# A change to a kernel

A Trainium2 kernel in raw Bass. Each change is traced through the code before it is run; then its result is given, and at the end why.

## The inputs

From the reference program:

~~~python
D_MODEL = 1024
BATCH = 1
SEQ = 1024
DEPTH = 1
DEC_BATCH = 8
DEC_SEQ = 1
PAST_LEN = 8192
PAGE_SIZE = 128
D_MIX = D_MODEL
D_CONV = D_MIX // 2
D_RET = D_MIX - D_CONV
RET_HEADS = 4
RET_HD = D_RET // RET_HEADS
CONV_WIDTH = 31
CONV_BUF = CONV_WIDTH - 1
RET_CHUNK = 128
ROPE_BASE = 10000.0
N_EXPERTS = 64
TOP_K = 6
N_GROUPS = 8
TOPK_GROUPS = 4
D_EXPERT = D_MODEL // 4
D_SHARED = D_EXPERT
ROUTED_SCALE = 2.5
MOE_BLOCK = 128
EPS = 1e-6
D_IN = 2 * D_CONV + 4 * D_RET
kernel_name = 'hybrid_conv_retention_moe_step'
F32 = jnp.float32
_drawn_inputs = setup_inputs
def setup_inputs(seed: int = 0) -> dict:
    key = jax.random.key(seed)
    ks = jax.random.split(key, 32)
    nrm = jax.random.normal
    D = D_MODEL
    return {
        'x_prompt': nrm(ks[0], (BATCH, SEQ, D), F32),
        'x_sample': nrm(ks[1], (DEC_BATCH, DEC_SEQ, D), F32),
        'c_prompt': nrm(ks[2], (BATCH, D), F32),
        'c_sample': nrm(ks[3], (DEC_BATCH, D), F32),
        'state_conv': 0.5 * nrm(ks[4], (DEPTH, DEC_BATCH, CONV_BUF, D_CONV), F32),
        'state_ret': 4.0 * nrm(ks[5], (DEPTH, DEC_BATCH, RET_HEADS, RET_HD, RET_HD), F32),
        'w_ada': 0.5 * D ** -0.5 * nrm(ks[6], (DEPTH, D, 6 * D), F32),
        'b_ada': 0.02 * nrm(ks[7], (DEPTH, 6 * D), F32),
        'g_mix': 1.0 + 0.02 * nrm(ks[8], (DEPTH, D), F32),
        'g_ffn': 1.0 + 0.02 * nrm(ks[9], (DEPTH, D), F32),
        'w_in': D ** -0.5 * nrm(ks[10], (DEPTH, D, D_IN), F32),
        'conv_w': CONV_WIDTH ** -0.5 * nrm(ks[11], (DEPTH, CONV_WIDTH, D_CONV), F32),
        'conv_b': 0.02 * nrm(ks[12], (DEPTH, D_CONV), F32),
        'conv_norm_g': 1.0 + 0.02 * nrm(ks[13], (DEPTH, D_CONV), F32),
        'conv_norm_b': 0.02 * nrm(ks[14], (DEPTH, D_CONV), F32),
        'ret_norm_g': 1.0 + 0.02 * nrm(ks[15], (DEPTH, D_RET), F32),
        'ret_norm_b': 0.02 * nrm(ks[16], (DEPTH, D_RET), F32),
        'w_out': D_MIX ** -0.5 * nrm(ks[17], (DEPTH, D_MIX, D), F32),
        'w_router': D ** -0.5 * nrm(ks[18], (DEPTH, D, N_EXPERTS), F32),
        'router_bias': 0.01 * nrm(ks[19], (DEPTH, N_EXPERTS), F32),
        'w1': D ** -0.5 * nrm(ks[20], (DEPTH, N_EXPERTS, D, D_EXPERT), F32),
        'w3': D ** -0.5 * nrm(ks[21], (DEPTH, N_EXPERTS, D, D_EXPERT), F32),
        'w2': D_EXPERT ** -0.5 * nrm(ks[22], (DEPTH, N_EXPERTS, D_EXPERT, D), F32),
        'ws1': D ** -0.5 * nrm(ks[23], (DEPTH, D, D_SHARED), F32),
        'ws3': D ** -0.5 * nrm(ks[24], (DEPTH, D, D_SHARED), F32),
        'ws2': D_SHARED ** -0.5 * nrm(ks[25], (DEPTH, D_SHARED, D), F32),
        'g_final': 1.0 + 0.02 * nrm(ks[26], (D,), F32),
    }
def setup_inputs(seed=0):
    import zlib
    import numpy as np
    out = dict(_drawn_inputs(seed))
    spreads = {}
    factors = {'g_mix': 2.864,
     'conv_norm_g': 4.073,
     'conv_norm_b': 6.124,
     'ret_norm_b': 5.031,
     'g_final': 7.669,
     'conv_b': 3.279,
     'ret_norm_g': 2.783}
    for name, (base, spread) in spreads.items():
        noise = np.random.default_rng([zlib.crc32(name.encode()), seed]).standard_normal(out[name].shape)
        drawn = base * np.exp(spread * noise) if base else spread * noise
        out[name] = __import__('jax').numpy.asarray(drawn.astype(out[name].dtype))
    for name, factor in factors.items():
        out[name] = (out[name] * factor).astype(out[name].dtype)
    return out
~~~

## The kernel

This version passes the check below. Parts that the changes do not touch are left out, as marked.

~~~python
import math
import numpy as np
import concourse.bass as bass
import concourse.mybir as mybir
from concourse.alu_op_type import AluOpType as ALU
from contextlib import ExitStack
P = 128
D = 1024
KT = D // P
SEQ, NS = 1024, 8
TP = SEQ // P
NT = TP + 1
ROWS = NT * P
DC, DR, H, HD = 512, 512, 4, 128
# ... lines 15 to 17 left out
NE, NG, PER, TOPG, TOPK = 64, 8, 8, 4, 6
DE = 256
FT = DE // P
EPS = 1e-6
BIG = 1e30
TOKENS = SEQ + NS
RANKS = (10, 8, 7, 7, 6, 6, 6, 6, 6, 5, 5, 5, 5, 5, 5, 5) + (4,) * 10 + (3,) * 19 + (2,) * 12 + (1,) * 7
RING = 4
def groups():
    rest = [[x for x in range(NE) if RANKS[x] % 4 == r] for r in range(4)]
    made = [[x] for x in rest[0]]
    for big, small in ((3, 1), (2, 2)):
        while len(rest[big]) > (big == small) and rest[small]:
            made.append([rest[big].pop(0), rest[small].pop()])
    while rest[3]:
        made.append([rest[3].pop(0) for _ in range(min(4, len(rest[3])))])
    assert not rest[1] and not rest[2]
    return made
def units_of(group):
    return -(-sum(RANKS[x] for x in group) // 4)
def even_order(made):
    pace = sum(units_of(x) for x in made) / NE
    order, units, experts = [], 0, 0
    while made:
        best = min(made, key=lambda x: abs(units + units_of(x) - pace * (experts + len(x))))
        made.remove(best)
# ... lines 44 to 50 stand in the diff
    own = [(LINE.index(x), q) for x in group for q in range(RANKS[x])]
    own += [(own[-1][0], own[-1][1] + 1 + q) for q in range(-len(own) % 4)]
# ... lines 53 to 59 stand in the diff
NX = NU
EVEN, ODD = (NX + 1) // 2, NX // 2
LAST = tuple(max(n // 4 for n, (x, _) in enumerate(QUARTERS) if x == s) for s in range(NE))
SLOT, FREE, free = [], [], [-1] * (RING + 1)
for s in range(NE):
    r = min(range(RING + (s < NE - 8)), key=lambda x: free[x])
    SLOT.append(r)
# ... lines 67 to 72 stand in the diff
SW = D * NS // P
WE = KT * 2 * DE + FT * D
LAST_COLS = 2 * P + NS
GROUP = 3
EARLY = 3
SHARED_AT = (-1,) * EARLY + tuple(8 + 6 * n for n in range(NT - EARLY))
F32, BF16, I32 = mybir.dt.float32, mybir.dt.bfloat16, mybir.dt.int32
ACT = mybir.ActivationFunctionType
AX = mybir.AxisListType
GA, GB, GQ, GK, GV, GG = range(6)
class Steps:
    def __init__(self, eng, sem):
        self.eng, self.sem, self.base, self.k = eng, sem, 0, 0
    def add(self, ins):
        ins.then_inc(self.sem, 1)
        self.k += 1
    def link(self, ins):
        self.add(ins)
        self.eng.wait_ge(self.sem, self.base + self.k)
    def at(self, base):
        self.base, self.k = base, 0
def build(nc, t, out):
    with ExitStack() as ctx:
# ... lines 96 to 113 left out
        h2T_ready, router_done, score_ready, topk_done, cvec_in, cvec_ready, glu_last_out = (
            sem(n) for n in "h2T_ready router_done score_ready topk_done cvec_in cvec_ready glu_last_out".split())
        newconv_out, newret_out, s0_in, sconv_in, s_pe, s_act, s_dve, s_rows_stored = (
            sem(n) for n in "newconv_out newret_out s0_in sconv_in s_pe s_act s_dve s_rows_stored".split())
        h2T_stored, sh_w1_in, sh_up, sh_silu, sh_hid, sh_downs, sh_copied = (
            sem(n) for n in "h2T_stored sh_w1_in sh_up sh_silu sh_hid sh_downs sh_copied".split())
        sh_in, sh_stored = ([sem(f"{n}{g}") for g in range(2)] for n in ("sh_in", "sh_stored"))
        (S_U0, S_U1, S_POSED, S_CROSS, S_SUM1, S_SUM2, S_RET_POSED, S_WOUT, S_SSQ_SUM, S_H2_POSED, S_ROUTER) = range(1, 12)
        (S_GLU, S_ROT, S_TAPS, S_CONV, S_CROSSED, S_GN_VAR, S_CEN, S_RET, S_CNORM, S_GATED, S_X2, S_H2) = range(1, 13)
        (S_SIG, S_VG, S_QT, S_GN_STD, S_SQ, S_STD, S_CATB, S_CATA1, S_CATA2, S_CATA3, S_CATA, S_SSQ, S_STD2, S_H2T, S_SCORE) = range(1, 16)
        vmask_ready, state_mm, state_upd, disp_in, pos_done, table_filled, spare_in = (
            sem(n) for n in "vmask_ready state_mm state_upd disp_in pos_done table_filled spare_in".split())
        dest_ready, slots_out, slot_in, slot_posed, slot_ready, rank_ready, rank_posed, line_ready, shw_in = (
            sem(n) for n in "dest_ready slots_out slot_in slot_posed slot_ready rank_ready rank_posed line_ready shw_in".split())
        xgT_ready, rounds_posed, h_done, silu_ready, hid_ready, hid_posed, hidT_ready, y_done, y_evac = (
            sem(n) for n in "xgT_ready rounds_posed h_done silu_ready hid_ready hid_posed hidT_ready y_done y_evac".split())
        x3_ready, fin_ssq, fin_std, dve_step, pool_step = (
            sem(n) for n in "x3_ready fin_ssq fin_std dve_step pool_step".split())
        pool_free, sp_free, x2_in, sample_in, x3s_ready, sample_ready = (
            sem(n) for n in "pool_free sp_free x2_in sample_in x3s_ready sample_ready".split())
# ... lines 134 to 141 stand in the diff
        fin_ready, fin_stored = sem("fin_ready"), sem("fin_stored")
        more_in, more_ready, rounds_known = sem("more_in"), sem("more_ready"), sem("rounds_known")
        gathered, scattered = ([sem(f"{n}{r}") for r in range(2)] for n in ("gathered", "scattered"))
        def scratch(name, shape, dt=F32):
            return nc.dram_tensor(name, shape, dt, kind="Internal").ap()
        mod_rows = scratch("mod_rows", (1 + NS, 6 * D))
        x2_rows_s = scratch("x2_rows_s", (NS, D))
        h2_rows = scratch("h2_rows", (TOKENS, D))
        acc_rows = scratch("acc_rows", (2 * TABLE, D))
        list_tab = scratch("list_tab", (NE * LCAP, 2))
        h2T_rows = scratch("h2T_rows", ((TP - 2) * P, D))
        shared_rows = scratch("shared_rows", (TOKENS, D))
        W = sb("W", [P, KT * 3072 + KT * D])
        ada_w = [W[:, 24576 + 2048 * r:26624 + 2048 * r].rearrange("p (k n) -> p k n", k=2) for r in range(4)]
        w_in = W[:, 0:KT * 3072].rearrange("p (k n) -> p k n", k=KT)
        w_out = W[:, KT * 3072:KT * 4096].rearrange("p (k n) -> p k n", k=KT)
        w_heads = W[:, 0:KT * 3072].rearrange("p (k g h d) -> p k g h d", k=KT, g=6, h=H)
        kept = W[:, 3 * WE:4 * WE]
        S0 = kept[:, 0:4096].rearrange("p (b h e) -> p b h e", b=NS, h=H)
        vmask = kept[:, 4096:5120].rearrange("p (b e) -> p b e", b=NS)
        qk_s = kept[:, 5120:5376].rearrange("p (x z d) -> p x z d", x=2, z=2)
        q_s, k_s = kept[:, 5120:5248], kept[:, 5248:5376]
        same_b, sc_s = kept[:, 5376:5504], kept[:, 5504:5568]
        mid = W[:, 2 * WE:3 * WE]
        cbuf = mid[:, 0:992].rearrange("p (c b w) -> p c b w", c=CT, b=NS)
        cprod = mid[:, 1024:2016].rearrange("p (c b w) -> p c b w", c=CT, b=NS)
        junk_s = mid[:, 1024:1280]
        cross_all = mid[:, 2048:3072].rearrange("p (b e) -> p b e", b=NS)
        rot_s, h2_s = mid[:, 3072:3328].rearrange("p (x z d) -> p x z d", x=2, z=2), mid[:, 3072:3328]
        sig_s, glu_s, v_s, sg_s, o_s, part_s = (mid[:, 3328 + 128 * x:3456 + 128 * x] for x in range(6))
        gret_s = mid[:, 4096:4352]
        qT_s = mid[:, 4352:4480]
        cv_s, sq_s = (mid[:, 4480 + 32 * x:4512 + 32 * x].rearrange("p (c b) -> p c b", c=CT) for x in range(2))
        bn_s, mv_s, gstd_s, qk_c = mid[:, 4544:4550], mid[:, 4550:4552], mid[:, 4552:4553], mid[:, 4553:4554]
        ssq_s, std_s, rstd_s = (mid[:, 4554 + x:4555 + x] for x in range(3))
        own_row = mid[:, 4560:4560 + NS]
        cat_s = mid[:, 4608:4864].rearrange("p (k b) -> p k b", k=KT)
        xs, gates_s, As, Bs = (mid[:, 5120 + 256 * x:5376 + 256 * x] for x in range(4))
        shw = W[:, 0:WE]
        ring = [W[:, WE * (r + 1):WE * (r + 2)] for r in (3, 1, 0, 2)] + [shw]
        assert RING == 4
        QW = D // 4
# ... lines 184 to 194 stand in the diff
        rows_c = sb("rows_c", [P, 11])
        q_dec, k_dec, s_dec = rows_c[:, 0:4], rows_c[:, 4:8], rows_c[:, 8:9]
        lt = sb("lt", [P, NG, NG])
        tri = sb("tri", [P, P])
        counts = sb("counts", [P, NE])
        pick_s = sb("pick_s", [P, NE])
        toks = sb("toks", [P, NT])
        list_val = sb("list_val", [P, TOPK, 2])
        list_row = sb("list_row", [P, 8], I32)
        dcol = sb("dcol", [P, 3 + ROUNDS])
        ones64 = sb("ones64", [P, NE])
        w_rt = sb("w_rt", [P, KT, NE])
        bias_r = sb("bias_r", [P, NE])
        mods = sb("mods", [P, 5, D])
        A_m, B_m, gt_m, A_f, B_f = (mods[:, v, :] for v in range(5))
        gret = sb("gret", [P, 2, DR])
        ada_aux = mods[:, 3:5, :].rearrange("p v n -> p (v n)").rearrange("p (v n) -> p v n", v=8)
        ada_bias, ada_gain = ada_aux[:, 0:6, :], ada_aux[:, 6:8, :]
        ada_part = [gret[:, s // 2, 256 * (s % 2):256 * (s % 2) + 256] for s in range(4)]
        cvec = sb("cvec", [P, 12])
# ... lines 215 to 233 left out
        S = sb("S", [P, H, HD])
# ... lines 235 to 249 left out
        slot_cur = tok_cur[:, 1, 0:1]
# ... lines 251 to 262 left out
        U = [ctx.enter_context(nc.psum_tensor(f"U{i}", [P, 512], F32)) for i in range(2)]
        X = ctx.enter_context(nc.psum_tensor("X", [P, D], F32))
        T0 = ctx.enter_context(nc.psum_tensor("T0", [P, 512], F32))
        R = ctx.enter_context(nc.psum_tensor("R", [P, D], F32))
# ... lines 267 to 274 left out
        sh_h2T = [W[:, WE + GROUP * D * g:WE + GROUP * D * (g + 1)].rearrange("p (t k n) -> p t k n", t=GROUP, k=KT) for g in range(2)]
# ... lines 276 to 279 left out
        xgs, y_sbs = (xg_b, x_t[:, :]), (y_sb[:, :], y_sb_b)
# ... lines 281 to 309 left out
        x2_s, gt_s, g_s = (gret[:, 0, SW * x:SW * x + SW] for x in range(3))
        same_row = maskT[:, 0, :]
        VECTOR = (1, 0, 2, 3, 4, 5)
# ... lines 313 to 317 left out
        def scores_of(m):
            if isinstance(m, int):
                return sc_2[:, m % 2, :]
            return sc_2[:, bass.ds((m + 4) % 2, 1), :].rearrange("p a e -> p (a e)")
# ... lines 322 to 325 left out
        def in_pieces(rows):
            return rows.rearrange("b (c n) -> (b c) n", n=SW)
        def sh_width(g):
            return LAST_COLS if g == 2 else GROUP * P
# ... lines 330 to 335 left out
        def _(sp):
            def load_ada(p):
# ... lines 338 to 340 left out
                sp.dma_start(ada_w[r], t["w_ada"][0][256 * k:256 * k + 256, D * v:D * v + D].rearrange(
                    "(k p) n -> p k n", p=P)).then_inc(ada_in[r], 16)
            def store_mod(x):
                sp.wait_ge(mod_ready, x + 1)
                for j in range(4):
                    at = D * VECTOR[x] + 256 * j
                    sp.dma_start(mod_rows[:, at:at + 256], ada_part[x % 4][32 * j:32 * j + 9, :]).then_inc(mod_stored, 16)
# ... lines 348 to 352 left out
            for j in range(4):
                cols = slice(256 * j, 256 * j + 256)
                rows = t["b_ada"].rearrange("a (v n) -> a v n", v=6)[0:1, :, cols]
                sp.dma_start(ada_bias[32 * j:32 * j + 32], rows.to_broadcast([32, 6, 256])).then_inc(bada_in, 16)
                for x, name in enumerate(("g_mix", "g_ffn")):
# ... lines 358 to 361 left out
            for n, name in enumerate(("conv_b", "conv_norm_g", "conv_norm_b")):
                sp.dma_start(cvrow[4 * n:4 * n + 4, :], t[name][0].rearrange("(c p) -> c p", p=P)).then_inc(cvec_in, 16)
            sp.dma_start(cv[0:CW, :, :], t["conv_w"][0].rearrange("w (c p) -> w c p", p=P)).then_inc(cvec_in, 16)
            for x, g in enumerate(ORDER):
                sp.dma_start(w_in[:, :, 512 * g:512 * g + 512],
                             t["w_in"][0][:, 512 * g:512 * g + 512].rearrange("(k p) n -> p k n", p=P)).then_inc(win_in[x], 16)
# ... lines 368 to 374 left out
            def load_next(i):
# ... lines 376 to 378 left out
                else:
                    sp.dma_start(x_t[:, :], t["x_prompt"][0][bass.ds((i + 1) * P, P), :]).then_inc(x_in, 16)
            def load_rope(i):
                sp.wait_ge(k_rot, i + 1)
                sp.dma_start(rope[:, :, :], t["rope"][bass.ds((i + 1) * P, P)]).then_inc(rope_in, 16)
            def store_route(m):
                sp.wait_ge(x2_ready, m + 1)
                sp.dma_start(acc_rows[bass.ds(m * P, P), :], xr[:, :]).then_inc(x2_stored, 16)
                sp.wait_ge(h2_ready, m + 1)
                sp.dma_start(h2_rows[bass.ds(m * P, P), :], xr[:, :]).then_inc(h2_stored, 16)
            def load_residual(j):
# ... lines 390 to 394 left out
                sp.dma_start(xr[:, :], t["x_prompt"][0][bass.ds(j * P, P), :]).then_inc(xr_in, 16)
# ... lines 396 to 418 left out
            def store_h2T(m):
                sp.wait_ge(h2T_ready, m + 1)
                sp.dma_start(h2T_rows[bass.ds(m * P, P), :], cat[:, :, :].rearrange("p k n -> p (k n)")).then_inc(h2T_stored, 16)
            sp.dma_start(acc_rows[SEQ:TABLE, :], t["zeros"]).then_inc(spare_in, 16)
            with sp.Fori(2, TP - 1) as i:
                sp.dma_start(acc_rows[bass.ds(i * 2 * P + TABLE - 4 * P, 2 * P), :], t["zeros"]).then_inc(spare_in, 16)
# ... lines 425 to 441 left out
            def pieces(rows):
                return [(slice(32 * j, 32 * j + NS), rows[:, QW * j:QW * j + QW]) for j in range(4)]
# ... lines 444 to 446 left out
            def load_group(g):
                sp.wait_ge(h2T_stored, 16 * (TP - 2))
                for x in range(GROUP):
                    at = (GROUP * g + x) * P
                    sp.dma_start(sh_h2T[g][:, x, :, :].rearrange("p k n -> p (k n)"), h2T_rows[at:at + P, :]).then_inc(sh_in[g], 16)
# ... lines 452 to 460 left out
            sp.dma_start(acc_rows[(TP - 2) * P:(TP - 1) * P, :], xr[:, :]).then_inc(x2_stored, 16)
# ... lines 462 to 466 left out
            for o, m in ((gates_s, 2), (As, 4), (Bs, 3)):
                for rows, piece in pieces(mod_rows[1:9, D * m:D * m + D]):
                    sp.dma_start(o[rows, :], piece).then_inc(smod_in, 16)
            load_group(1)
            load_residual(TP - 1)
            def load_up(e, r, x):
                sp.dma_start(ring[r][:, KT * DE * x:KT * DE * (x + 1)], t[("w1", "w3")[x]][0][bass.ds(e, 1)].rearrange(
                    "a (p k) n -> p (a k n)", p=P)).then_inc(ring_in[r], 16)
            def load_down(e, r):
                sp.dma_start(ring[r][:, KT * 2 * DE:],
                             t["w2"][0][bass.ds(e, 1)].rearrange("a (p f) n -> p (a f n)", p=P)).then_inc(ring_in[r], 16)
# ... lines 478 to 489 left out
            for rows, piece in pieces(x2_rows_s):
                sp.dma_start(piece, xs[rows, :]).then_inc(s_rows_stored, 16)
            sp.wait_ge(s_dve, S_H2)
            for rows, piece in pieces(h2_rows[SEQ:TOKENS, :]):
                sp.dma_start(piece, h2_s[rows, :]).then_inc(s_rows_stored, 16)
# ... lines 495 to 507 left out
            def load_in_line(s):
# ... lines 509 to 511 left out
                load_up(e, SLOT[s], 0)
                load_up(e, SLOT[s], 1)
                if FREE[s] >= 0:
                    sp.wait_ge(y_done, FREE[s] + 1)
                load_down(e, SLOT[s])
# ... lines 517 to 528 left out
            for s in range(4, NE):
                if s == SLOT.index(RING):
                    sp.wait_ge(sh_up, 12)
                load_in_line(s)
            rounds = sp.value_load(rounds_i, min_val=0, max_val=ROUNDS)
            with sp.Fori(0, ROUNDS) as rd:
                with sp.If(rd < rounds):
                    with sp.Fori(0, NE) as s:
                        b = rd * NE + s
                        sp.wait_ge(scattered[1], 16 * ODD)
                        sp.wait_ge(scattered[0], 16 * EVEN + 16 * b)
                        sp.sem_inc(sp_free, 1)
                        sp.wait_ge(y_done, NX + b)
                        sp.sem_inc(sp_free, 1)
                        e = sp.value_load(line_i[0:1, bass.ds(s, 1)], min_val=0, max_val=NE - 1)
                        c = sp.value_load(caps_i[0:1, bass.ds(s, 1)], min_val=0, max_val=max(CAPS))
                        rows = list_tab[bass.ds(e * LCAP + c + rd * P, P), :]
                        sp.dma_start(more, rows).then_inc(more_in, 16)
                        for i in range(4):
                            sp.dma_start(more_tok[32 * i:32 * i + 32], rows.rearrange("(q t) a -> t q a", q=4)).then_inc(more_in, 16)
                        load_expert(e, 0)
            sp.wait_ge(x2_in, 16)
            for n in range(2):
                sp.wait_ge(sh_stored[n], 16 * ((NT + 1 - n) // 2))
# ... lines 553 to 558 stand in the diff
                rows = slice(b * P // NS, (b + 1) * P // NS)
                sp.dma_start(gt_s[rows], in_pieces(mod_rows[1 + b:2 + b, 5 * D:6 * D])).then_inc(sample_in, 16)
                sp.dma_start(g_s[rows], t["g_final"].rearrange("(c n) -> c n", n=SW)).then_inc(sample_in, 16)
# ... lines 562 to 573 stand in the diff
            sp.wait_ge(sample_ready, 1)
            sp.dma_start(in_pieces(out["y_sample"][:, 0, :]), acc_s).then_inc(fin_stored, 16)
            sp.wait_ge(fin_stored, 16 * NT)
            sp.wait_ge(glu_last_out, 16)
            sp.wait_ge(newconv_out, 16 * (1 + CT))
        @block.tensor
        def _(pe):
            mm, tr = nc.tensor.matmul, nc.tensor.transpose
            pe.wait_ge(start_act, 1)
            for k in range(KT):
                last = tr(X[:, 16 * k:16 * k + 9], xr[0:9, P * k:P * k + P], ident[0:9, 0:9])
            last.then_inc(start_pe, 1)
            pe.wait_ge(start_act, 2)
            def ada_pair(p):
                x, k2, r = p // 4, p % 4, p % 4
                pe.wait_ge(ada_in[r], 16 * (p // 4 + 1))
                if k2 == 0 and x > 1:
                    pe.wait_ge(mod_ready, x - 1)
                for k in range(2):
                    for j in range(4):
                        last = mm(R[32 * j:32 * j + 32, 512 * (x % 2):512 * (x % 2) + 256], cT[:, 2 * k2 + k, :],
# ... lines 595 to 618 left out
            def project(i, g, done, free, n):
                pe.wait_ge(free, n)
                if isinstance(i, int) and i == 0:
                    pe.wait_ge(win_in[ORDER.index(g)], 16)
# ... lines 623 to 639 left out
            def state_product(n):
                half, h = n // H, n % H
                rows = slice(32 * h, 32 * h + NS)
                pe.wait_ge(state_upd, floor(n - 1))
                mm(R[:, 512 * (n % 2):512 * (n % 2) + 512], k_s[rows, :], vmask[rows, 4 * half:4 * half + 4, :],
                   start=True, stop=True).then_inc(state_mm, 1)
            def sh_up_part(g, f, x, first=0, past=KT):
                if first == 0:
                    pe.wait_ge((sh_w1_in, shw_in)[x], 16)
                    if g < 2:
                        pe.wait_ge(sh_in[g], 16 * GROUP)
                    pe.wait_ge((sh_silu, sh_hid)[x], sh_free[2 * g + f])
                for k in range(first, past):
                    at = KT * DE * x + DE * k + P * f
                    rows = last_h2T[:, k, :] if g == 2 else sh_h2T[g][:, :, k, :]
                    last = mm(sh_pair(g, f)[x][:, 0:sh_width(g)], shw[:, at:at + P], rows, start=k == 0, stop=k == KT - 1)
                if past == KT:
                    last.then_inc(sh_up, 1)
            def sh_down(n):
                g, at, rows = min(n // GROUP, 2), P * (n % GROUP), sh_rows(n)
                pe.wait_ge(shw_in, 32)
                pe.wait_ge(sh_hid, 5 if n < GROUP else 6)
                pe.wait_ge(sh_copied, n)
                for half in range(2):
                    for f in range(FT):
                        last = mm(X[0:rows, 512 * half:512 * half + 512], sh_hidT[g][f][:, at:at + rows],
                                  sh_w2[:, f, 512 * half:512 * half + 512], start=f == 0, stop=f == FT - 1)
                last.then_inc(sh_downs, 1)
            def sample_project():
# ... lines 669 to 671 left out
                for bank, (first, past) in enumerate(((0, 4), (4, 6))):
# ... lines 673 to 677 left out
            def rows_trans(at, src):
                return tr(U[at // 512][:, at % 512:at % 512 + P], src, ident[:, :])
            def few_sum(at, src, done):
                for c in range(CT):
                    last = mm(Us[:, at:at + NS], mean_w[:, :], src[:, c, :], start=c == 0, stop=c == CT - 1)
# ... lines 683 to 689 left out
            def router(m, n, rows=h2T):
                pe.wait_ge(h2T_ready, m + 1)
                pe.wait_ge(S_ready, n)
                for k in range(KT):
                    last = mm(R2[:, 0:NE], rows[:, k, :], w_rt[:, k, :], start=k == 0, stop=k == KT - 1)
# ... lines 695 to 882 left out
            def tiles_of(parts):
                step = math.gcd(*(width for _, width, _ in parts))
                for at, width, weights in parts:
                    for x in range(at, at + width, step):
# ... lines 887 to 899 left out
            def down(n, parts):
                pe.wait_ge(hidT_ready, n + 1)
                pe.wait_ge(y_evac, n)
                for half in range(2):
                    for f in range(FT):
                        at = KT * 2 * DE + D * f + 512 * half
                        for cols, weights in tiles_of(parts):
                            last = mm(R[cols, 512 * half:512 * half + 512], hidT[:, f, cols], weights[:, at:at + 512],
                                      start=f == 0, stop=f == FT - 1)
                last.then_inc(y_done, 1)
# ... lines 910 to 945 left out
            def parts_of(x):
                parts = []
                for at in range(4):
                    s = QUARTERS[4 * x + at][0]
                    if parts and parts[-1][0] == s:
                        parts[-1][2] += 1
                    else:
                        parts.append([s, at, 1])
                return [(at, width, ring[SLOT[s]]) for s, at, width in parts]
            def await_weights(x):
                for s in sorted({s for s, q in QUARTERS[4 * x:4 * x + 4] if q == 0}):
                    pe.wait_ge(ring_in[SLOT[s]], 48 * USE[s])
# ... lines 958 to 977 left out
            with pe.Fori(0, ROUNDS) as rd:
                with pe.If(rd < rounds):
                    with pe.Fori(0, NE) as s:
                        b = rd * NE + s
                        pe.wait_ge(ring_in[0], 48 * SLOT.count(0) + 48 + 48 * b)
# ... lines 983 to 989 left out
        def _(act):
# ... lines 991 to 1117 left out
            def store_shared(n):
                act.wait_ge(sh_copied, n + 1)
                if n < EARLY:
                    act.dma_start(acc_rows[TABLE + P * n:TABLE + P * n + P, :], sh_y[n % 2]).then_inc(sh_stored[n % 2], 16)
                else:
                    act.dma_start(shared_rows[P * n:P * n + sh_rows(n), :], sh_y[n % 2][0:sh_rows(n), :]).then_inc(sh_stored[n % 2], 16)
# ... lines 1124 to 1191 left out
            last_sum(TP, acc_s, x3s_ready, 1)
            act.wait_ge(fin_ssq, 1)
            for i in range(TP):
                last_sum(i, acc_t[i], x3_ready, i + 1)
# ... lines 1196 to 1200 left out
        def _(dve):
# ... lines 1202 to 1218 left out
            def ada_vector(x):
# ... lines 1220 to 1223 left out
                ins = v.tensor_tensor(o, R[:, 512 * (x % 2):512 * (x % 2) + 256], ada_bias[:, VECTOR[x], :], ALU.add)
                if VECTOR[x] in (1, 4):
                    link(ins)
                    ins = v.scalar_tensor_tensor(o, o, 1.0, ada_gain[:, VECTOR[x] // 4, :], ALU.add, ALU.mult)
                ins.then_inc(mod_ready, 1)
# ... lines 1229 to 1249 left out
            def conv(first, last):
                ins = None
                for w in range(first, last):
                    for c in range(CT):
                        if w == 0:
                            ins = v.tensor_scalar(cv[:, c, :], win[:, c, 0:P], cw[:, c, 0:1], cvec[:, c:c + 1], ALU.mult, ALU.add)
                        else:
                            dve.wait_ge(dve_step, own.base + conv_step[c])
                            ins = v.scalar_tensor_tensor(cv[:, c, :], win[:, c, w:w + P], cw[:, c, w:w + 1], cv[:, c, :],
                                                         ALU.mult, ALU.add)
                        if w < CW - 1:
                            own.add(ins)
                            conv_step[c] = own.k
                return ins
# ... lines 1264 to 1281 left out
            def groups_kept(m, scores):
# ... lines 1283 to 1289 left out
                for g in range(NG):
                    ins = v.max(top8s[:, PER * g:PER * g + PER], sel[:, PER * g:PER * g + PER])
                link(ins)
# ... lines 1293 to 1325 left out
            def place(m, chosen, n, tile=None):
# ... lines 1327 to 1339 left out
                v.tensor_copy(list_val[:, :, 0], toks[:, bass.ds(tile, 1)].to_broadcast([P, TOPK]))
                v.tensor_scalar(list_row[:, 0:TOPK], t8d[:, 0:TOPK], -1.0, None, ALU.add).then_inc(dest_ready, 1)
                dve.wait_ge(dest_ready, m + 1)
            def body(i, front=True, tail=True, route=True, nxt=True, lag=True, late=True):
# ... lines 1344 to 1370 left out
                if tail:
# ... lines 1372 to 1382 left out
                    for h in range(H):
                        ins = v.scalar_tensor_tensor(S[:, h, :], S[:, h, :], float(GAMMA[h] ** P), R24[:, h, :], ALU.mult, ALU.add)
                    link(ins)
                    ins = v.tensor_tensor(o_t[:, :, :], o_t[:, :, :], inner, ALU.add)
                    ins.then_inc(S_ready, 1)
                    dve.wait_ge(S_ready, j + 1)
                if tail:
                    for h in range(H):
                        ins = v.bn_stats(bn[:, h, :], o_t[:, h, :])
                    link(ins)
                    v.memset(scrap[:, :], 0.0)
                    for h in range(H):
                        ins = v.bn_aggr(mv[:, h, :], bn[:, h, :])
                    ins.then_inc(gn_var, 1)
# ... lines 1397 to 1402 left out
                if tail:
                    dve.wait_ge(gn_std, j + 1)
                    link(v.reciprocal(gstd[:, :], gstd[:, :]))
                    for h in range(H):
                        ins = v.tensor_scalar(o_t[:, h, :], o_t[:, h, :], mv[:, h, 0:1], gstd[:, h:h + 1], ALU.subtract, ALU.mult)
                    ins.then_inc(gn_ready, 1)
# ... lines 1409 to 1441 left out
            with dve.Fori(5, TP - 1) as i:
                own.at((i - 5) * DVE_LOOP + before)
                body(i)
                assert own.k == DVE_LOOP, own.k
            own.at(before + DVE_LOOP * (TP - 6))
# ... lines 1447 to 1473 left out
            def sample_cross():
                dve.wait_ge(s_pe, S_CROSS)
                for half in range(2):
                    ins = v.tensor_tensor(cross_all[:, 4 * half:4 * half + 4], U[half][:, :].rearrange("p (b e) -> p b e", b=4),
                                          own_row[:, 4 * half:4 * half + 4].unsqueeze(2).to_broadcast([P, 4, HD]), ALU.mult)
                ins.then_inc(s_dve, 1)
# ... lines 1480 to 1551 left out
            def blk_y(x):
                dve.wait_ge(y_done, x + 1)
                dve.wait_ge(gate_ready, x + 1)
                dve.wait_ge(scattered[x % 2], 16 * (x // 2))
                if x == 0:
                    dve.wait_ge(h2_stored, 16 * TP)
                v.scalar_tensor_tensor(y_sbs[x % 2], R[:, :], slot_w[:, x:x + 1], gate_t, ALU.mult, ALU.mult).then_inc(y_evac, 1)
# ... lines 1559 to 1586 left out
            for h in range(H):
                ins = v.scalar_tensor_tensor(S[:, h, :], S[:, h, :], float(GAMMA[h] ** P), R24[:, h, :], ALU.mult, ALU.add)
            link(ins)
            v.tensor_tensor(o_t[:, :, :], o_t[:, :, :], inner, ALU.add).then_inc(S_ready, 1)
            dve.wait_ge(S_ready, TP)
            for h in range(H):
                ins = v.bn_stats(bn[:, h, :], o_t[:, h, :])
            link(ins)
            v.memset(scrap[:, :], 0.0)
            for h in range(H):
                ins = v.bn_aggr(mv[:, h, :], bn[:, h, :])
            ins.then_inc(gn_var, 1)
# ... lines 1599 to 1602 left out
            for h in range(H):
                ins = v.tensor_scalar(o_t[:, h, :], o_t[:, h, :], mv[:, h, 0:1], gstd[:, h:h + 1], ALU.subtract, ALU.mult)
            ins.then_inc(gn_ready, 1)
# ... lines 1606 to 1665 left out
            v.tensor_scalar(gate_on, U[0][:, 256:256 + NU], float(SEQ), None, ALU.is_lt)
            v.tensor_scalar(gate_off, U[0][:, 256:256 + NU], float(SEQ), None, ALU.is_ge)
# ... lines 1668 to 1700 left out
            with dve.Fori(0, ROUNDS) as rd:
                with dve.If(rd < rounds):
                    with dve.Fori(0, NE) as s:
                        b = rd * NE + s
                        dve.wait_ge(more_in, 80 * b + 80)
                        v.tensor_scalar(tok_cur[:, 0, :], more_tok[:, :, 0], quart[:, 0:1], 4.0, ALU.add, ALU.mult)
                        v.tensor_copy(slot_cur, more[:, 0:1]).then_inc(more_ready, 1)
                        v.tensor_scalar(more_on, more[:, 0:1], float(SEQ), None, ALU.is_lt)
                        v.tensor_scalar(more_off, more[:, 0:1], float(SEQ), None, ALU.is_ge).then_inc(gate_ready, 1)
                        dve.wait_ge(gate_ready, NX + 2 * b + 1)
                        dve.wait_ge(y_evac, NX + b)
                        v.tensor_scalar(gate_t, gt_f, more_on, more_off, ALU.mult, ALU.add).then_inc(gate_ready, 1)
                        dve.wait_ge(gathered[0], 64 * EVEN + 64 * b + 64)
                        transposed(NX + b, 0, 0)
                        blk_hid(NX + b)
                        blk_hidT(NX + b)
                        dve.wait_ge(y_done, NX + b + 1)
                        dve.wait_ge(gate_ready, NX + 2 * b + 2)
                        v.scalar_tensor_tensor(y_sbs[0], R[:, :], more[:, 1:2], gate_t, ALU.mult, ALU.mult).then_inc(y_evac, 1)
            def finish(i):
                dve.wait_ge(fin_std, i + 1)
# ... lines 1722 to 1739 stand in the diff
            dve.wait_ge(fin_std, NT)
            link(v.reciprocal(rstd_f[TP], std_f[TP]))
            v.scalar_tensor_tensor(acc_s, acc_s, rstd_f[TP], g_s, ALU.mult, ALU.mult).then_inc(sample_ready, 1)
        @block.gpsimd
        def _(pool):
            g_ = nc.gpsimd
            own = Steps(pool, pool_step)
            def shift(i):
                pool.wait_ge(h_scaled, i + 1)
                g_.tensor_tensor(x_t[:, :], x_t[:, :], B_m, ALU.add).then_inc(h_ready, 1)
            def ret_out(j):
                o = o_t[:, :, :].rearrange("p h e -> p (h e)")
                pool.wait_ge(gn_ready, j + 1)
                own.link(g_.tensor_tensor(o, o, gret[:, 0, :], ALU.mult))
                own.link(g_.tensor_tensor(o, o, gret[:, 1, :], ALU.add))
                pool.wait_ge(sg_ready, j + 1)
                g_.tensor_tensor(o, o, sg[:, :], ALU.mult).then_inc(ret_ready, 1)
            def fill_list(m, rows=P):
                pool.wait_ge(dest_ready, m + 1)
                pool.sem_inc(pool_free, 1)
                for k in range(TOPK):
                    pool.indirect_dma_start(list_tab, bass.IndirectOffsetOnAxis(ap=list_row[0:rows, k:k + 1], axis=0),
                                            list_val[0:rows, k, :], None, bounds_check=NE * LCAP - 1,
                                            oob_is_err=False).then_inc(slots_out, 16)
# ... lines 1764 to 1774 left out
            with pool.Fori(4, TP) as i:
                own.at((i - 4) * POOL_LOOP + before)
                fill_list(i - 4)
                ret_out(i - 1)
                shift(i + 1)
                assert own.k == POOL_LOOP, own.k
            own.at(before + (TP - 4) * POOL_LOOP)
            pool.wait_ge(s_act, S_VG)
            pool.wait_ge(sconv_in, 48)
            g_.tensor_tensor(vmask, v_s.unsqueeze(1).to_broadcast([P, NS, HD]), bc(own_row, [P, NS, HD]), ALU.mult).then_inc(vmask_ready, 1)
            fill_list(TP - 4)
            ret_out(TP - 1)
            def gather(x):
                pool.wait_ge(xgT_ready, floor(x - 1))
                if x == 0:
                    pool.wait_ge(wout_done, TP)
                if x == 1:
                    pool.wait_ge(sh_up, 12)
                at = tok_qb[:, :, x:x + 1]
                for q in range(4):
                    pool.indirect_dma_start(xgs[x % 2][:, QW * q:QW * q + QW], None, h2_quarters,
                                            bass.IndirectOffsetOnAxis(ap=at[:, q, :], axis=0),
                                            bounds_check=4 * TOKENS - 1, oob_is_err=False).then_inc(gathered[x % 2], 16)
            def scatter(x):
                at = slot_i[:, x:x + 1]
# ... lines 1800 to 1807 stand in the diff
            fill_list(TP - 1, NS)
            fill_list(TP)
            pool.wait_ge(line_ready, 1)
            pool.wait_ge(slots_out, 16 * TOPK * NT)
            for c in range(2):
                pool.indirect_dma_start(lists[:, c, :, :].rearrange("p j a -> p (j a)"), None, list_q,
                                        bass.IndirectOffsetOnAxis(ap=quarter_i[:, c:c + 1], axis=0),
                                        bounds_check=NE * LCAP // 32 - 1, oob_is_err=False).then_inc(slot_in, 16)
            pool.wait_ge(slot_ready, 1)
            pool.wait_ge(h2_stored, 16 * TP)
            pool.wait_ge(s_rows_stored, 128)
            for x in range(3):
                gather(x)
            pool.wait_ge(spare_in, 16 * 6)
            pool.wait_ge(x2_stored, 16 * TP)
            for x in range(NX):
                if x + 3 < NX:
                    gather(x + 3)
                if x == ODD_FIRST:
                    for n in range(2):
                        pool.wait_ge(sh_stored[n], 16 * ((EARLY + 1 - n) // 2))
                scatter(x)
            pool.wait_ge(rounds_known, 1)
            rounds = pool.value_load(rounds_i, min_val=0, max_val=ROUNDS)
            with pool.Fori(0, ROUNDS) as rd:
                with pool.If(rd < rounds):
                    with pool.Fori(0, NE) as s:
                        b = rd * NE + s
                        pool.wait_ge(more_ready, b + 1)
                        pool.sem_inc(pool_free, 1)
                        for q in range(4):
                            pool.indirect_dma_start(xgs[0][:, QW * q:QW * q + QW], None, h2_quarters,
                                                    bass.IndirectOffsetOnAxis(ap=tok_cur[:, 0, q:q + 1], axis=0),
# ... lines 1841 to 1848 stand in the diff
DVE_LOOP = 155
POOL_LOOP = 2
def constants():
    f = np.float32
    pos = np.concatenate([np.arange(SEQ), np.full(ROWS - SEQ, PAST)]).astype(f)
    inv = (10000.0 ** (-np.arange(HD // 2) / (HD // 2))).astype(f)
    ang = pos[:, None] * inv[None, :]
    cos, sin = np.cos(ang.astype(np.float64)), np.sin(ang.astype(np.float64))
    i = np.arange(P, dtype=np.float64)
    gam = np.array(GAMMA)
    rel = i[None, :] - i[:, None]
    mask = np.where(rel[:, None, :] >= 0, gam[None, :, None] ** np.maximum(rel, 0)[:, None, :], 0.0) * HD ** -0.5
    rows = np.concatenate([gam[None, :] ** (i[:, None] + 1) * HD ** -0.5, gam[None, :] ** (P - 1 - i[:, None]),
                           np.repeat(gam * HD ** -0.5, P // H)[:, None], i[:, None], (i // 32)[:, None] / 4], 1)
    g = np.arange(NG)
    token = np.arange(ROWS).reshape(NT, P).T
    e, entry = np.arange(NE), np.arange(LCAP)
    def every(row):
        return np.tile(np.asarray(row, dtype=np.float64)[None, :], (P, 1))
    base = every(LCAP * e + 1.0)
    return {
# ... lines 1870 to 1872 left out
        "rows_c": rows, "lt": np.tile((g[None, :] < g[:, None])[None], (P, 1, 1)),
# ... lines 1874 to 1876 left out
        "dcol": np.concatenate([LCAP // 32 * i[:, None], np.resize([q for _, q in QUARTERS], 2 * P).reshape(2, P).T,
                                np.tile(P * np.arange(ROUNDS)[None, :], (P, 1))], 1),
        "zeros": np.zeros((2 * P, D)),
        "slot_base": np.array([[TABLE * TABLE_OF[QUARTERS[4 * u + p // 32][0]] for u in range(NU)] for p in range(P)]),
        "disp": np.concatenate([every(NE - 1.0 - e), every(np.resize([LINE[x] for x, _ in QUARTERS], 2 * P)), every(LINE), every(CAPS), base], 1),
    }
OUTS = {
    "y_prompt": (1, SEQ, D), "y_sample": (NS, 1, D), "new_conv_prompt": (1, 1, CW - 1, DC), "new_ret_prompt": (1, 1, H, HD, HD),
# ... lines 1885 to 1903 left out
~~~

## The check

Each version is built for the chip and then run in the instruction-level simulator with its race detector on. The run must end, and the outputs must be finite and agree with the reference within bounds. A version can fail by a data race, a semaphore race, a deadlock, NaN or inf, wrong values, a read of memory that it has not written, or a refusal by the build. The simulator fills memory that was never written with NaN and refuses most reads of bytes that still belong to an earlier tile. The race detector takes semaphore waits and drains, with what follows from them, as order. Queue order serves between TensorE's matmuls and transposes, except in the row-tile case below; on another engine it does not order a compute instruction's write after an earlier compute instruction's read, whatever the distance. It also counts as data races, when nothing orders them, two engines on one PSUM bank and 32-partition quadrant, reads included; two matmuls from different row tiles of one tiling mode into one bank and quadrant; and two Pool instructions in which different Q7 cores both read or both write the same 16 partitions, the cores being counted from each operand's start partition. A wait on an engine's compute instruction covers its earlier compute instructions. Most reads of SBUF or PSUM bytes last written under another tensor's name are refused, padding included.

## Change 1, to the kernel above

~~~diff
--- before.py
+++ after.py
@@ -44,7 +44,9 @@
         order.append(best)
         units, experts = units + units_of(best), experts + len(best)
     return order
-GROUPS = even_order(groups())
+MADE = groups()
+CLOSING = [x for x in MADE if len(x) == 1 and RANKS[x[0]] == 4][-2:]
+GROUPS = even_order([x for x in MADE if x not in CLOSING]) + CLOSING
 LINE = tuple(x for group in GROUPS for x in group)
 QUARTERS = ()
 for group in GROUPS:
@@ -53,7 +55,8 @@
     QUARTERS += tuple(own)
 NU = len(QUARTERS) // 4
 TABLE_OF = tuple(i % 2 for group in GROUPS for i in range(len(group)))
-ODD_FIRST = min(n // 4 for n, (x, _) in enumerate(QUARTERS) if TABLE_OF[x])
+ODD_UNITS = [n // 4 for n, (x, _) in enumerate(QUARTERS) if TABLE_OF[x]]
+ODD_FIRST, ODD_LAST = min(ODD_UNITS), max(ODD_UNITS)
 assert NU % 2 == 1 and all(len({x for x, _ in QUARTERS[4 * u:4 * u + 4]}) < 3 for u in range(NU))
 TABLE = 10 * P
 NOWHERE = 4 * TABLE
@@ -67,6 +70,7 @@
     FREE.append(free[r])
     free[r] = LAST[s]
 USE = tuple(SLOT[:s + 1].count(SLOT[s]) for s in range(NE))
+assert {SLOT[NE - 4], SLOT[NE - 3]} == {1, 2} and max(LAST[NE - 4], LAST[NE - 3]) <= ODD_LAST
 CAPS = tuple(32 * sum(x == s for x, _ in QUARTERS) for s in range(NE))
 ROUNDS = -(-(TOKENS - min(CAPS)) // P)
 LCAP = -(-(max(CAPS) + P * ROUNDS) // 32) * 32
@@ -134,8 +138,9 @@
         ada_in = [sem(f"ada_in{r}") for r in range(4)]
         win_in = [sem(f"win_in{g}") for g in range(6)]
         ring_in = [sem(f"ring_in{r}") for r in range(RING + 1)]
-        acc_in = [win_in[0], win_in[1]] + [win_in[2 + i // 2] for i in range(TP - 2)]
-        acc_there = [16 + 32, 16 + 32] + [16 + 64] * (TP - 2)
+        acc_in = win_in[0:5] + ada_in[0:3]
+        acc_there = [16 + 16] * 5 + [96 + 16] * 3
+        odd_in, odd_there = sh_in[0], 16 * GROUP + 16 * TP
         rows_summed = win_in[5]
         assert TP == 8
         gate_ready = sem("gate_ready")
@@ -184,11 +189,9 @@
         h2_quarters = h2_rows.rearrange("t (i c) -> (t i) c", i=4)
         xg_b, y_sb_b = (W[:, (RING + 1) * WE + D * i:(RING + 1) * WE + D * i + D] for i in range(2))
         shared_t = [shw[:, D * i:D * i + D] for i in range(TP - EARLY)]
-        acc_t = [W[:, WE + D * i:WE + D * i + D] for i in range(TP)]
-        acc_s = W[:, WE + TP * D:WE + TP * D + SW]
-        odd_t = [W[:, WE + (TP + 1 + i) * D:WE + (TP + 1 + i) * D + D] for i in range(TP)]
-        odd_s = W[:, WE + TP * D + SW:WE + TP * D + 2 * SW]
-        sh_s = W[:, WE + TP * D + 2 * SW:WE + TP * D + 3 * SW]
+        odd_t = [W[:, D * (TP - EARLY + i):D * (TP - EARLY + i) + D] for i in range(TP)]
+        odd_s, sh_s, acc_s = (W[:, D * (2 * TP - EARLY) + SW * x:D * (2 * TP - EARLY) + SW * x + SW] for x in range(3))
+        acc_t = [W[:, 3 * WE + D * i:3 * WE + D * i + D] for i in range(TP)]
         ident = sb("ident", [P, P])
         mean_w = sb("mean_w", [P, P])
         maskT = sb("maskT", [P, H, P])
@@ -553,6 +556,12 @@
             sp.dma_start(g_fin, everywhere(t["g_final"].rearrange("(a n) -> a n", a=1))).then_inc(x2_in, 16)
             for i in range(EARLY, TP):
                 sp.dma_start(shared_t[i - EARLY], shared_rows[P * i:P * i + P, :]).then_inc(x2_in, 16)
+            sp.wait_ge(y_done, ODD_LAST + 1)
+            sp.wait_ge(scattered[ODD_LAST % 2], 16 * (ODD_LAST // 2 + 1))
+            for i in range(EARLY, TP + EARLY):
+                sp.dma_start(odd_t[i % TP], acc_rows[TABLE + P * (i % TP):TABLE + P * (i % TP) + P, :]).then_inc(odd_in, 16)
+            sp.dma_start(odd_s, in_pieces(acc_rows[TABLE + SEQ:TABLE + TOKENS, :])).then_inc(sample_in, 16)
+            sp.dma_start(sh_s, in_pieces(shared_rows[SEQ:TOKENS, :])).then_inc(sample_in, 16)
             sp.dma_start(same_row, t["same_row"]).then_inc(sample_in, 16)
             sp.dma_start(x2_s, in_pieces(x2_rows_s)).then_inc(sample_in, 16)
             for b in range(NS):
@@ -562,12 +571,10 @@
             sp.wait_ge(scattered[0], 16 * EVEN + 16 * NE * rounds)
             sp.sem_inc(sp_free, 1)
             sp.wait_ge(scattered[1], 16 * ODD)
-            sp.dma_start(acc_s, in_pieces(acc_rows[SEQ:TOKENS, :])).then_inc(sample_in, 16)
-            sp.dma_start(odd_s, in_pieces(acc_rows[TABLE + SEQ:TABLE + TOKENS, :])).then_inc(sample_in, 16)
-            sp.dma_start(sh_s, in_pieces(shared_rows[SEQ:TOKENS, :])).then_inc(sample_in, 16)
             for i in range(TP):
                 sp.dma_start(acc_t[i], acc_rows[P * i:P * i + P, :]).then_inc(acc_in[i], 16)
-                sp.dma_start(odd_t[i], acc_rows[TABLE + P * i:TABLE + P * i + P, :]).then_inc(acc_in[i], 16)
+                if i == 0:
+                    sp.dma_start(acc_s, in_pieces(acc_rows[SEQ:TOKENS, :])).then_inc(sample_in, 16)
             for i in range(TP):
                 sp.wait_ge(fin_ready, i + 1)
                 sp.dma_start(out["y_prompt"][0][P * i:P * i + P, :], acc_t[i]).then_inc(fin_stored, 16)
@@ -1722,18 +1729,18 @@
                 link(v.reciprocal(rstd_f[i], std_f[i]))
                 v.scalar_tensor_tensor(acc_t[i], acc_t[i], rstd_f[i], g_fin, ALU.mult, ALU.mult).then_inc(fin_ready, 1)
             dve.wait_ge(x2_in, 16 * (2 + TP - EARLY))
+            dve.wait_ge(odd_in, odd_there)
+            for i in range(EARLY, TP):
+                link(v.tensor_tensor(odd_t[i], odd_t[i], shared_t[i - EARLY], ALU.add))
+            dve.wait_ge(sample_in, 16 * 20)
+            link(v.tensor_tensor(odd_s, odd_s, sh_s, ALU.add))
             dve.wait_ge(sample_in, 16 * 21)
             link(v.tensor_tensor(acc_s, acc_s, odd_s, ALU.add))
-            link(v.tensor_tensor(acc_s, acc_s, sh_s, ALU.add))
             link(v.tensor_tensor(acc_s, acc_s, gt_s, ALU.mult))
             v.tensor_tensor(acc_s, acc_s, x2_s, ALU.add).then_inc(x3s_ready, 1)
             for i in range(TP):
                 dve.wait_ge(acc_in[i], acc_there[i])
-                ins = v.tensor_tensor(acc_t[i], acc_t[i], odd_t[i], ALU.add)
-                if i >= EARLY:
-                    link(ins)
-                    ins = v.tensor_tensor(acc_t[i], acc_t[i], shared_t[i - EARLY], ALU.add)
-                ins.then_inc(x3_ready, 1)
+                v.tensor_tensor(acc_t[i], acc_t[i], odd_t[i], ALU.add).then_inc(x3_ready, 1)
                 if i > 0:
                     finish(i - 1)
             finish(TP - 1)
@@ -1800,8 +1807,9 @@
                 pool.wait_ge(y_evac, x + 1)
                 if x > 0:
                     pool.wait_ge(scattered[1 - x % 2], 16 * ((x + 1) // 2))
-                pool.indirect_dma_start(acc_rows, bass.IndirectOffsetOnAxis(ap=at, axis=0), y_sbs[x % 2], None,
-                                        bounds_check=2 * TABLE - 1, oob_is_err=False,
+                rows = 2 * TABLE if x <= ODD_LAST else TABLE
+                pool.indirect_dma_start(acc_rows[0:rows, :], bass.IndirectOffsetOnAxis(ap=at, axis=0), y_sbs[x % 2], None,
+                                        bounds_check=rows - 1, oob_is_err=False,
                                         compute_op=ALU.add).then_inc(scattered[x % 2], 16)
             fill_list(TP - 3)
             fill_list(TP - 2)
@@ -1841,8 +1849,8 @@
                                                     bounds_check=4 * TOKENS - 1, oob_is_err=False).then_inc(gathered[0], 16)
                         pool.wait_ge(y_evac, NX + b + 1)
                         pool.sem_inc(pool_free, 1)
-                        pool.indirect_dma_start(acc_rows, bass.IndirectOffsetOnAxis(ap=slot_cur, axis=0), y_sbs[0], None,
-                                                bounds_check=2 * TABLE - 1, oob_is_err=False,
+                        pool.indirect_dma_start(acc_rows[0:TABLE, :], bass.IndirectOffsetOnAxis(ap=slot_cur, axis=0), y_sbs[0], None,
+                                                bounds_check=TABLE - 1, oob_is_err=False,
                                                 compute_op=ALU.add).then_inc(scattered[0], 16)
 GAMMA = [1.0 - 2.0 ** (-5.0 - h) for h in range(H)]
 TAPS = (16, 19, 19, 28)
~~~

### Trace

**Step 1, the hunks.**
- H1: `CLOSING` takes two rank-4 singletons out of `even_order` and puts them last in `GROUPS`.
- H2: `ODD_UNITS` gives `ODD_FIRST` and `ODD_LAST`.
- H3: a new assert on `SLOT` and `LAST`.
- H4: `acc_in` gets one semaphore per tile; `odd_in` is `sh_in[0]`.
- H5: `odd_t`, `odd_s`, `sh_s`, `acc_s`, `acc_t` move inside `W`.
- H6/H7: SP loads the odd table, `odd_s` and `sh_s` early, `acc_t` and `acc_s` late.
- H8: DVE adds shared rows to the odd tiles, waits on `sample_in` at 16*20, then at 16*21.
- H9/H10: scatters past `ODD_LAST`, and those of the rounds, are narrowed to `acc_rows[0:TABLE]`.

**Step 2, does the ordering satisfy the asserts?** `MADE` holds singletons 1 and 16..25, fourteen (3,1) pairs, nine (2,2) pairs, one quad and one triple. Units total 57, so `NU` is odd, `EVEN` is 29 and `ODD` is 28. `CLOSING` is [24],[25]. The pace is 55/64. In 64ths, each group shifts the drift as follows: rank-4 singleton +9, expert 1 +73, one-unit pair -46, two-unit pair +18, (0,56) +82, quad -28, triple +27.

The greedy starts 9, 18, then the quad (-10), -1, 8, 17, 26, -20, -2, 7, 16, and so on. It ends with pair (8,51) at 1, pair (47,48) at -45, expert 1 at 28, (0,56) at 110. `LINE` therefore ends 8, 51, 47, 48, 1, 0, 56, 24, 25. Experts 0 and 56 occupy units 52..54, and 24 and 25 take units 55 and 56. Expert 56 is second in its group, hence in table 1, so `ODD_LAST` = 54. The quad occupies units 2..4, so `ODD_FIRST` = 2.

**Step 3, the slots.** Running the allocation by hand to s=54 leaves `free` = 45, 46, 43, 45, 46 for slots 0..4. Then s=55 takes slot 2 (48), s=56 slot 0 (48), s=57 slot 3 (49), s=58 slot 1 (49), s=59 slot 0 (51), s=60 slot 2 (54), s=61 slot 1 (54), s=62 slot 3 (55), s=63 slot 0 (56). `{SLOT[60], SLOT[61]}` is {2, 1} and both `LAST` are 54, so H3's assert holds. Tightest reuse found near the tail: s=59 waits for unit 48 and is first used at unit 50. With one unit of lookahead in the PE that works; the PE's unit loop is left out.

**Step 4, bytes of `W`.** `WE` = 4096 + 2048 = 6144 and `SW` = 64. `shared_t` covers 0..5120, `odd_t` 5120..13312, `odd_s`/`sh_s`/`acc_s` 13312..13504, `acc_t` 18432..26624. So `odd_t` lies over the end of `shw` (slot 4), slot 2 (6144..12288) and the start of slot 1. Could a down projection still read those? SP runs `sp.wait_ge(y_done, ODD_LAST + 1)`, which is 55. Slots 1 and 2 end at unit 54 and slot 4 at unit 46; `y_done` covers earlier PE instructions. `acc_t` lies over slots 3 and 0, last read at units 55 and 56, and its loads follow the full counts of `scattered`, which follow every `y_evac`. No overlap survives.

**Step 5, odd rows in DRAM.** Is every table-1 write complete when `odd_t` loads? `scattered[0]` must reach 16*28 = 448, the even scatters 0..54. Scatter 54 waited for `scattered[1]` at 16*27, which is units 1..53. Scatter 56 cannot supply the count early: it waits for 55, and 55 waits for 448. The zeros precede the scatters by `spare_in`, and the early shared rows are covered by the `sh_stored` waits. Scatters 55 and 56, all table 0, now name only `acc_rows[0:TABLE]`, disjoint from the loads. Round scatters use `slot_cur`, with no table offset. That race is excluded.

**Step 6, reused tile semaphores.** `sh_in[0]` has 48 from `load_group(0)`; eight odd loads bring it to 176 = `odd_there`. The order i%TP = 3,4,5,6,7,0,1,2 covers all tiles. `win_in[0:5]` hold 16 each, target 32. `ada_in[r]` holds six loads, 96, target 112. Their earlier PE waits precede `y_done` 55. Each is waited on at its full total, so no partial count arises.

**Step 7, `sample_in`.** SP now issues, in order: `odd_s` (1), `sh_s` (2), `same_row` (3), `x2_s` (4), then eight pairs `gt_s`/`g_s` (20). Next come only the wait on `scattered[0]`, `sp.sem_inc(sp_free, 1)` and the wait on `scattered[1]`. Then `acc_t[0]` and `acc_s`, which also increments `sample_in`: the 21st. DVE runs `dve.wait_ge(sample_in, 16 * 20)` followed by `odd_s + sh_s`.

Does anything keep `acc_s` from being issued before that wait is met? It would have to be an SP wait on `sample_in`, on a DVE step after the wait, or on something that follows one of these. The printed lines between the `g_s` load and the `acc_s` load contain none of these. The scatters depend on `y_evac`, which DVE completes before this tail.

So all 21 DMAs may be in flight together. With `acc_s` fully counted, 320 is reached while any one of the other twenty is missing all 16 increments, `odd_s` included. With partial counts, several can be short. The Trainium skill's "DMA: Bandwidth & Descriptors" page says that completion is not FIFO per issuing engine, and that two in-flight DMAs sharing one semaphore let the later one's increments fill an earlier wait. SP queue order therefore does not close it.

The replaced code had only the wait at the full 21, where no substitution is possible. Its paired accumulator tiles likewise waited for 16+64, the total of both tiles.

**Step 8, the remainder of DVE's tail.** Could `odd_t` be used before its shared add? Each add is linked on `dve_step`, and `acc_t[i]` follows `acc_there[i]`. `x2_in` is waited on at its full 7*16. The 16*21 wait before `acc_s` is a full total. All operands are SBUF fp32. Values come out equal up to the order of addition.

**Step 9, weighing.** The layout, slots, asserts and narrowed scatters hold on the printed lines. The one fault is the intermediate count: the wait for 320 on `sample_in` can be met by the increments of `acc_s`, which nothing orders after it. It follows from missing order on every schedule, whether or not a run reads stale bytes. An unordered read of `odd_s` or `sh_s` is the secondary symptom. Forecast: a semaphore race on `sample_in`. The remaining doubt is whether the checker credits one queue's DMAs with completing in order.

Verdict before the run: it fails with a semaphore race (chance of passing: 20 in 100).

### Result

The version failed with a semaphore race.

~~~text
SemaphoreRace: DVE (I-10280) waits for semaphore $227 sample_in >= 320, which can be met by SP (I-1612) (incremented it to 16), SP (I-1613) (incremented it to 32), SP (I-1614) (incremented it to 48), SP (I-1615) (incremented it to 64), SP (I-1616) (incremented it to 80), SP (I-1617) (incremented it to 96), SP (I-1618) (incremented it to 112), SP (I-1619) (incremented it to 128), SP (I-1620) (incremented it to 144), SP (I-1621) (incremented it to 160), SP (I-1622) (incremented it to 176), SP (I-1623) (incremented it to 192), SP (I-1624) (incremented it to 208), SP (I-1625) (incremented it to 224), SP (I-1626) (incremented it to 240), SP (I-1627) (incremented it to 256), SP (I-1628) (incremented it to 272), SP (I-1629) (incremented it to 288), SP (I-1630) (incremented it to 304), SP (I-1631) (incremented it to 320) and also by SP (I-1613) (incremented it to 32), SP (I-1614) (incremented it
~~~

## Trying a fix

Step 7 already found this fault. The message's sample_in >= 320 is DVE's `dve.wait_ge(sample_in, 16 * 20)`; its SP increments are the sample loads. The message is cut, but step 7's substitute is the 21st, `acc_s`. SP has to order that load after the first 20 increments.

~~~diff
--- before.py
+++ after.py
@@ -575,4 +575,5 @@
                 sp.dma_start(acc_t[i], acc_rows[P * i:P * i + P, :]).then_inc(acc_in[i], 16)
                 if i == 0:
+                    sp.wait_ge(sample_in, 16 * 20)
                     sp.dma_start(acc_s, in_pieces(acc_rows[SEQ:TOKENS, :])).then_inc(sample_in, 16)
             for i in range(TP):
~~~

SP waits for 320 when only twenty increments of 16 have been issued, so all twenty have landed before `acc_s` can add its own. DVE's wait for 320 then has one meaning, and the total stays 21. The twenty loads need nothing that follows on SP, so no deadlock arises. `odd_in`, `acc_in` and `scattered` are waited on at full or ordered counts. The remaining risk is a second fault hidden by the first, in the new layout or in left-out lines. Chance of passing: 84 in 100.

The patched version passed the check.

The run confirms that holding `acc_s` until the first twenty loads have landed closes the race, and that no second fault shows in the check; the patched version was not run on a chip. This cures the fault and keeps the early `odd_s + sh_s`. It gives up the overlap of the twenty loads with `acc_s` and `acc_t[1]` to `acc_t[7]`. A separate semaphore for `acc_s` would keep that overlap, but no run tested it.

## Why change 1 failed

A wait below a DMA semaphore's final total is safe only if each increment that it does not count is ordered after the wait, or after the increments that it counts. The Trainium skill's "DMA: Bandwidth & Descriptors" page gives the ground, as step 7 says. Before the change, DVE's only printed wait on `sample_in` was at the full 16*21. Whether a chip would let DVE add a stale `odd_s` or `sh_s` was not run.

The trace in hindsight. The forecast was right. Step 7 decided it by counting 21 increments against a wait for 20 and finding no SP wait that holds `acc_s` back; it holds.

The result settles step 9's doubt for this wait: the checker does not credit these DMAs' increments on `sample_in` with landing in queue order. The patched version keeps the layout, slots and narrowed scatters, so those raise no fault in the check. Step 3's remark on slot reuse leaned on the PE's left-out unit loop, but only as a condition. Step 9's possible unordered read of `odd_s` or `sh_s` is an effect of the same fault, and the patch removes it too.

To carry over. When a change adds a wait at less than a DMA semaphore's final total, list every later DMA on that semaphore and find what holds its issue until the wait is met or the counted DMAs have landed; issue order on the queue is not enough.
